# A change to a kernel

A Trainium2 kernel in raw Bass. Each change is traced through the code before it is run; then its result is given, and at the end why.

## The inputs

From the reference program:

~~~python
D_MODEL = 1024
BATCH = 1
SEQ = 256
DEPTH = 2
N_META = 16
Q_BLOCK = 128
ROPE_THETA = 500000.0
RMS_EPS = 1e-6
MLA_HEADS = 8
MLA_NOPE = 64
MLA_ROPE = 32
MLA_V = 64
MLA_Q_RANK = 384
MLA_KV_RANK = 256
DIFF_HEADS = 4
DIFF_DH = 64
DIFF_ROPE = DIFF_DH // 4
D_FF = -(-(8 * D_MODEL) // (3 * 256)) * 256
COL_Q_LAT = MLA_Q_RANK
COL_KV_LAT = MLA_KV_RANK
COL_K_ROPE = MLA_ROPE
COL_DIFF_Q = DIFF_HEADS * 2 * DIFF_DH
COL_DIFF_K = DIFF_HEADS * 2 * DIFF_DH
COL_DIFF_V = DIFF_HEADS * 2 * DIFF_DH
COL_GATE_A = D_MODEL
COL_GATE_B = D_MODEL
IN_COLS = COL_Q_LAT + COL_KV_LAT + COL_K_ROPE + COL_DIFF_Q + COL_DIFF_K + COL_DIFF_V + COL_GATE_A + COL_GATE_B
kernel_name = "hybrid_mla_diffattn_gated_block"
_drawn_inputs = setup_inputs
def setup_inputs(seed: int = 0) -> dict:
    key = jax.random.key(seed)
    ks = jax.random.split(key, 20)
    f32 = jnp.float32
    def w(k, shape, fan_in):
        return jax.random.normal(k, shape, f32) * (fan_in ** -0.5)
    def gain(k, shape):
        return 1.0 + 0.02 * jax.random.normal(k, shape, f32)
    return {
        "x": jax.random.normal(ks[0], (BATCH, SEQ, D_MODEL), f32),
        "meta_tokens": jax.random.normal(ks[1], (N_META, D_MODEL), f32),
        "norm_mix_pre": gain(ks[2], (DEPTH, D_MODEL)),
        "norm_mix_post": gain(ks[3], (DEPTH, D_MODEL)),
        "norm_ffn_pre": gain(ks[4], (DEPTH, D_MODEL)),
        "norm_ffn_post": gain(ks[5], (DEPTH, D_MODEL)),
        "w_in": w(ks[6], (DEPTH, D_MODEL, IN_COLS), D_MODEL),
        "mla_q_norm": gain(ks[7], (DEPTH, MLA_Q_RANK)),
        "mla_kv_norm": gain(ks[8], (DEPTH, MLA_KV_RANK)),
        "mla_w_uq": w(ks[9], (DEPTH, MLA_Q_RANK, MLA_HEADS * (MLA_NOPE + MLA_ROPE)), MLA_Q_RANK),
        "mla_w_ukv": w(ks[10], (DEPTH, MLA_KV_RANK, MLA_HEADS * (MLA_NOPE + MLA_V)), MLA_KV_RANK),
        "w_o_mla": w(ks[11], (DEPTH, MLA_HEADS * MLA_V, D_MODEL), MLA_HEADS * MLA_V),
        "diff_lambda": 0.1 * jax.random.normal(ks[12], (DEPTH, 4, DIFF_DH), f32),
        "diff_subln": gain(ks[13], (DEPTH, 2 * DIFF_DH)),
        "w_o_diff": w(ks[14], (DEPTH, DIFF_HEADS * 2 * DIFF_DH, D_MODEL), DIFF_HEADS * 2 * DIFF_DH),
        "w_out": w(ks[15], (DEPTH, D_MODEL, D_MODEL), D_MODEL),
        "w_gate_up": w(ks[16], (DEPTH, D_MODEL, 2 * D_FF), D_MODEL),
        "w_down": w(ks[17], (DEPTH, D_FF, D_MODEL), D_FF),
    }
def setup_inputs(seed=0):
    import zlib
    import numpy as np
    out = dict(_drawn_inputs(seed))
    spreads = {}
    factors = {'norm_ffn_post': 3.379,
     'mla_q_norm': 8.0,
     'mla_kv_norm': 7.302,
     'diff_lambda': 8.0,
     'diff_subln': 7.788}
    for name, (base, spread) in spreads.items():
        noise = np.random.default_rng([zlib.crc32(name.encode()), seed]).standard_normal(out[name].shape)
        drawn = base * np.exp(spread * noise) if base else spread * noise
        out[name] = __import__('jax').numpy.asarray(drawn.astype(out[name].dtype))
    for name, factor in factors.items():
        out[name] = (out[name] * factor).astype(out[name].dtype)
    return out
~~~

## The kernel

This version passes the check below. Parts that the changes do not touch are left out, as marked.

~~~python
import concourse.bass as bass
from concourse import mybir
from contextlib import ExitStack
import math
import numpy as np
P = 128
D_MODEL, SEQ, DEPTH, N_META = 1024, 256, 2, 16
TOK = SEQ + N_META
MLA_HEADS, NOPE, ROPE, MLA_V = 8, 64, 32, 64
Q_RANK, KV_RANK = 384, 256
DIFF_HEADS, DIFF_DH = 4, 64
DIFF_ROPE = DIFF_DH // 4
# ... lines 13 to 18 left out
KC = D_MODEL // P
QC, KVC = Q_RANK // P, KV_RANK // P
FC = D_FF // P
# ... lines 22 to 25 left out
SLOT = 8 * P
RING, RAW, AHEAD, BANKS = 8, 4, 6, 4
# ... lines 28 to 31 left out
B0, B1, A0, A1 = 0, 272, 272, 416
HEAD_SUMS = 448
E_COLS = A0 + 2 * P
T_A0, T_B0, T_A1, T_B1, T_B2 = 0, 128, 256, 272, 400
PT_COLS = 416
UNITS = DIFF_HEADS + MLA_HEADS
MAPS = 2 * DIFF_HEADS + MLA_HEADS
# ... lines 39 to 44 stand in the diff
    return u < DIFF_HEADS or (u - DIFF_HEADS) % 2 == 1
def token_chunks(t0):
    return [c for c in CH if c[0] >= t0]
NORMS = 7
PRE_MIX, NQ, NKV, NDIFF, POST_MIX, PRE_FFN, POST_FFN = range(NORMS)
PE_ADDS = {POST_MIX, POST_FFN, NORMS + POST_MIX, NORMS + POST_FFN}
LAST_NORM = NORMS * DEPTH - 1
CHUNKS = {PRE_MIX: KC, NQ: QC, NKV: KVC, POST_MIX: KC, PRE_FFN: KC, POST_FFN: KC}
ENDS = {"lat": [1] * 6, "dq": [1] * 4, "dk": [1] * 4, "dv": [1] * 4, "uq": [2, 2, 2], "ukv": [4, 4],
        "gate": [1] * 16, "oa": [2] * 4, "ob": [2] * 4, "out": [1] * 8, "gu": [1] * (2 * FC),
# ... lines 55 to 62 left out
GAIN_COLS = 80
FIRST = 4
X_PARTS = [(0, 1), (1, 2), (2, 4), (4, 6), (6, 8)]
X_OF = [0, 1, 2, 2, 3, 3, 4, 4]
PIECES = [(0, 1), (1, 2), (2, 3), (3, 4), (4, 6), (6, 8)]
# ... lines 68 to 74 left out
        self.slot, self.tile, self.name_of = {}, {}, []
# ... lines 76 to 91 left out
        self.emptied, counts = [], {}
# ... lines 93 to 96 left out
        self.bank, self.before = [], []
# ... lines 98 to 123 left out
def build_trunk(nc: bass.Bass, xT, x_rows, first_weights, weights, lam_in, consts, gain_rows, out):
    f32, f32r, bf16 = mybir.dt.float32, mybir.dt.float32r, mybir.dt.bfloat16
    ALU, ACT, AX = mybir.AluOpType, mybir.ActivationFunctionType, mybir.AxisListType
    plan = Plan()
    ctx = ExitStack()
    with ctx:
        base = -(-nc.sbuf_base // 32) * 32
        def place(at, tensors):
            made = []
            for name, shape, dt in tensors:
                size = int(np.prod(shape[1:])) * (2 if dt == bf16 else 4)
                made.append(nc.alloc_sbuf_tensor_at(name, shape, dt, offset=at))
                at += -(-size // 32) * 32
            return made, at
# ... lines 138 to 148 left out
        (head_rstd,), _ = place(base + 4 * ((RAW + 2 * RING) * SLOT + GAIN_COLS + 4 * KC * TOK + 6 * TOK), [("head_rstd", [P, DIFF_HEADS * TOK], f32)])
        (e_second,), _ = place(base + 4 * ((RAW + 2 * RING) * SLOT + GAIN_COLS + 4 * KC * TOK + 2 * TOK), [("e_second", [P, 2, A1], f32)])
# ... lines 151 to 153 left out
        lat_tmp_at = at - 4 * 3 * TOK
# ... lines 155 to 158 left out
        (q_t, dqk, v_tok, gates), at = place(att0, [
            ("q_t", [P, MLA_HEADS, TOK], f32), ("dqk_t", [P, 8, TOK], f32),
            ("v_tok", [P, 3, 1024], f32), ("gates", [P, 16, TOK], f32)])
        gates_last_at = at - 4 * TOK
        k_t = nc.alloc_sbuf_tensor_at("k_t", [P, MLA_HEADS, TOK], f32, offset=base + 4 * ((RAW + 2 * RING) * SLOT + GAIN_COLS + 3 * KC * TOK))
        lat_at = at
        (lat_hi, lat_lo), at = place(lat_at, [("lat_hi", [P, QC + KVC, TOK], f32r), ("lat_lo", [P, QC + KVC, TOK], f32r)])
        (e_t, pt, ptm), _ = place(lat_at, [("e_t", [P, 2, E_COLS], f32), ("pt", [P, 2, N_META + PT_COLS], f32), ("ptm", [P, UNITS, 16], f32)])
        assert _ <= at
        v_at = at
        (kv_t, dv_t), at = place(v_at, [("kv_t", [P, MLA_HEADS, TOK], f32), ("dv_t", [P, DIFF_HEADS, TOK], f32)])
        (am_hi, am_lo, od), _ = place(v_at, [("am_hi", [P, 4, TOK], f32r), ("am_lo", [P, 4, TOK], f32r),
# ... lines 171 to 176 stand in the diff
        q_rot = gates[:, 4:6, :]
        krope = dv_t[:, 0, :]
        (w_first,), _ = place(att0, [("w_first", [P, FIRST * SLOT], f32)])
        (x_tok, x_sq), _ = place(att0 + 4 * 16 * TOK, [("x_tok", [P, 3, D_MODEL], f32), ("x_sq", [P, 3, D_MODEL], f32)])
        dqk_at = att0 + 4 * MLA_HEADS * TOK
        (od_hi, od_lo), _ = place(dqk_at, [("od_hi", [P, 4, TOK], f32r), ("od_lo", [P, 4, TOK], f32r)])
        (ff_hi, ff_lo, gbuf, ubuf, sbuf_, pbuf), _ = place(att0, [
            ("ff_hi", [P, FC, TOK], f32r), ("ff_lo", [P, FC, TOK], f32r), ("gbuf", [P, 2, TOK], f32),
            ("ubuf", [P, 2, TOK], f32), ("sbuf", [P, 2, TOK], f32), ("pbuf", [P, 2, TOK], f32)])
        (gain_bc, r_tok), _ = place(_, [("gain_bc", [P, D_MODEL], f32), ("r_tok", [P, 2, D_MODEL], f32)])
        assert _ <= nc.sbuf_usable_end
        (o_tok, o_sq), _ = place(base + 4 * ((RAW + 2 * RING) * SLOT + GAIN_COLS + KC * TOK), [("o_tok", [P, 2, D_MODEL], f32), ("o_sq", [P, 2, D_MODEL], f32)])
# ... lines 189 to 217 left out
        ps = [ctx.enter_context(nc.psum_tensor(f"bank{i}", [P, 512], f32)) for i in range(8)]
        def sem(name):
            return ctx.enter_context(nc.semaphore(name))
        piece_in = [sem(f"piece_in{q}") for q in range(len(PIECES))]
        rows_in, row_squared = sem("rows_in"), sem("row_squared")
        piece_hi, piece_lo = sem("piece_hi"), sem("piece_lo")
        raw_in = [sem(f"raw_in{i}") for i in range(RAW)]
        x_in = [sem(f"x_in{q}") for q in range(5)]
        id_in, tables_in, mask_in, lam_loaded, out_done = (sem(n) for n in ("id_in", "tables_in", "mask_in", "lam_loaded", "out_done"))
        hi_ready, lo_ready = sem("hi_ready"), sem("lo_ready")
        pe_done, tile_free, act_free = sem("pe_done"), sem("tile_free"), sem("act_free")
        dve_step = sem("dve_step")
        warm_ready, const_ready, lam_ready, lam_exp = sem("warm_ready"), sem("const_ready"), sem("lam_ready"), sem("lam_exp")
        sq_ready, sq_added = sem("sq_ready"), sem("sq_added")
        norm_sum, norm_std, norm_rec, norm_bc, norm_ready = (sem(n) for n in ("norm_sum", "norm_std", "norm_rec", "norm_bc", "norm_ready"))
        r_ready, h_hi, h_lo = sem("r_ready"), sem("h_hi_ready"), sem("h_lo_ready")
        lat_ready_hi = sem("lat_hi_ready")
        rope_in, rope_done, kr_ready, kr_copied = sem("rope_in"), sem("rope_done"), sem("kr_ready"), sem("kr_copied")
        k_copied, q_placed = sem("k_copied"), sem("q_placed")
        v_ready, v_copied = sem("v_ready"), sem("v_copied")
        v_padded, probs_padded = sem("v_padded"), sem("probs_padded")
# ... lines 239 to 244 stand in the diff
        od_summed = sem("od_summed")
        od_squared, od_ready, od_hi_ready, od_lo_ready = sem("od_squared"), sem("od_ready"), sem("od_hi_ready"), sem("od_lo_ready")
        sig_ready, mix_ready, mix_hi, mix_lo = sem("sig_ready"), sem("mix_ready"), sem("mix_hi"), sem("mix_lo")
        gain_rows_in, r_turned, r_tok_ready = sem("gain_rows_in"), sem("r_turned"), sem("r_tok_ready")
        r_sent = sem("r_sent")
        o_done, o_summed, o_biased, o_rooted, o_scaled, o_inverse, o_ready = (
            sem(n) for n in ("o_done", "o_summed", "o_biased", "o_rooted", "o_scaled", "o_inverse", "o_ready"))
        silu_done, ff_prod, ff_hi_ready, ff_lo_ready = sem("silu_done"), sem("ff_prod"), sem("ff_hi_ready"), sem("ff_lo_ready")
# ... lines 253 to 255 left out
        def key_rotary_weights(n):
            raw = w_raw[:, n % RAW, 0:KC * ROPE].rearrange("p (k c) -> p k c", k=KC)
            return raw, w_hi[:, n % RING, 0:2 * KC * ROPE].rearrange("p (k c) -> p k c", k=KC)
        def bank_of(t):
            return plan.bank[t]
        def emptied(engine, t, more=0):
            by, count = plan.emptied[t]
            engine.wait_ge(act_free if by == "act" else tile_free, count + more)
        def head_blocks(l):
            return DIFF_HEADS * (TOK - T0(l)) // 32
        def maps_of(u):
# ... lines 267 to 272 stand in the diff
            return N_META if b >= 2 * DEPTH - 1 else 0
        @block.sync
        def _(sp):
            def load(n, width, i=None, per=0):
                m = n if i is None else n + per * i
                if n >= FIRST + RAW:
                    sp.wait_ge(lo_ready, m - RAW + 1)
                src = weights[bass.ds(m * P, P), 0:width] if i is not None else weights[m * P:(m + 1) * P, 0:width]
                sp.dma_start(w_raw[:, n % RAW, 0:width], src).then_inc(raw_in[n % RAW], 16)
            for i, (a, b) in enumerate(PIECES):
                if a in (0, 1, 2, 4, 6):
                    q = X_OF[a]
                    xs = slice(GAIN_COLS + a * TOK if a else 0, GAIN_COLS + X_PARTS[q][1] * TOK)
                    sp.dma_start(x_sb[:, xs], xT[:, xs]).then_inc(x_in[q], 16)
                if i >= 2:
                    ws = slice(FIRST * P * a, FIRST * P * b)
                    sp.dma_start(w_first[:, ws], first_weights[:, ws]).then_inc(piece_in[i], 16)
            load(4, SLOT)
            load(5, SLOT)
            load(6, SLOT)
            sp.dma_start(x_tok[:, 1:3, :], x_rows[:, D_MODEL:].rearrange("p (c d) -> p c d", c=2)).then_inc(rows_in, 16)
            sp.dma_start(x_tok[0:N_META, 0, :], x_rows[0:N_META, 0:D_MODEL]).then_inc(rows_in, 16)
            load(7, SLOT)
            sp.dma_start(cst[:, 0:P], consts[:, 0:P]).then_inc(id_in, 16)
            sp.dma_start(cst[:, P:], consts[:, 512:C_ALL]).then_inc(tables_in, 16)
            sp.dma_start(stage, consts[:, P:512 + P].rearrange("p (a b) -> p a b", a=2)[:, :, 0:256]).then_inc(mask_in, 16)
            sp.dma_start(lam_raw, lam_in).then_inc(lam_loaded, 16)
            first = FIRST + RAW
# ... lines 301 to 306 stand in the diff
                        load(first + j, SLOT, i, RING)
                for n in range(first + whole * RING, end):
                    load(n, SLOT)
                if l < DEPTH - 1:
                    with sp.Fori(0, KC // 2) as i:
                        for j in range(RING):
                            load(d0 + j, DOWN_SPLIT[j % 4] * P, i, RING)
                    first = d0 + 4 * KC
            sp.wait_ge(pe_done, plan.tile_done[plan.tile[DEPTH - 1, "out", KC - 1]])
            sp.dma_start(gain_bc[:, :], gain_rows).then_inc(gain_rows_in, 16)
            for c in range(2):
                for n in range(2):
                    cols = slice(n * HALF, (n + 1) * HALF)
                    sp.wait_ge(o_ready, 2 * c + n + 1)
                    sp.dma_start(out[c * P:(c + 1) * P, cols], o_tok[:, c, cols]).then_inc(out_done, 16)
            sp.wait_ge(out_done, 16 * 4)
        @block.scalar
        def _(act):
            def split(n, i=None, per=0):
# ... lines 326 to 328 left out
                act.wait_ge(raw_in[n % RAW], 16 * (n // RAW) + v)
                if n >= RING:
                    act.wait_ge(pe_done, plan.slot_done[n - RING] + u)
# ... lines 332 to 335 left out
                act.activation(w_hi[:, n % RING, :], w_raw[:, n % RAW, :], ACT.Copy).then_inc(hi_ready, 1)
# ... lines 337 to 347 left out
            def latent_root(K, bank, width, t0):
# ... lines 349 to 352 left out
                for c in range(n):
                    mm = act.activation(std[K % 2][:, c:c + 1], ps[bank][:, c:c + 1], ACT.Sqrt, bias=eps_h[:, c + 3 - n:c + 4 - n], scale=1.0 / width)
                mm.then_inc(norm_std, 1)
            def latent_eps(K):
                act.wait_ge(norm_std, K + 1)
                act.activation(eps_h, std[K % 2][:, 0:len(CH)], ACT.Square, scale=math.sqrt(EPS)).then_inc(eps_ready, 1)
            def latent(l, i):
                c0 = T0(l) if i < QC else 0
# ... lines 361 to 367 stand in the diff
            def root(K, bank, width, t0, heads=1, col=0):
                act.wait_ge(norm_sum, K)
                if K >= 2:
                    act.wait_ge(norm_rec, K - 1)
                n = heads * len(token_chunks(t0))
                act.activation(std[K % 2][:, 0:n], ps[bank][:, col:col + n], ACT.Sqrt, bias=eps, scale=1.0 / width).then_inc(norm_std, 1)
# ... lines 374 to 388 left out
            def piece_split(i):
                act.wait_ge(piece_in[i], 16)
                a, b = PIECES[i]
                ins = act.activation(w_hi[:, 0:FIRST, a * P:b * P], piece_of(w_first, a, b), ACT.Copy)
                if b == KC:
                    ins.then_inc(hi_ready, FIRST)
                else:
                    ins.then_inc(piece_hi, 1)
# ... lines 397 to 422 left out
            for l in range(DEPTH):
                t0, K0 = T0(l), NORMS * l
                S = lambda name, i=0: plan.slot[l, name, i]
                TL = lambda name, i=0: plan.tile[l, name, i]
# ... lines 427 to 442 left out
                act.activation(k_t[64:96, :, :], krope[64:96, None, :].to_broadcast([32, MLA_HEADS, TOK]), ACT.Copy).then_inc(kr_ready, 1)
                for n in range(S("dq") + 4, S("dk") + 4):
                    split(n + HI_AHEAD)
                for st, i in TURNS:
# ... lines 447 to 453 left out
                    if st == "ukv":
                        for h in range(4 * i, 4 * i + 4):
                            emptied(act, TL("ukv", h))
                            act.activation(k_t[0:64, h, :], kv_t[0:64, h, :], ACT.Copy).then_inc(k_copied, 1)
                def v_evac(g):
# ... lines 459 to 461 left out
                    for c, (a, b) in enumerate(KEYS):
                        n = b - a
                        if g == 0:
                            act.activation(v_tok[0:n, c, 0:512], ps[4 + c][0:n, :], ACT.Copy).then_inc(v_copied, 1)
# ... lines 466 to 471 stand in the diff
                            scale = DIFF_SCALE if u < DIFF_HEADS else pscale[:, part:part + 1]
                            last = act.activation(e[:, a:b], ps[bank][:, a:b], ACT.Exp, bias=mx[u % 2][:, s + part:s + part + 1],
                                                  scale=scale, accum_out=sm[u % 2][:, s + part:s + part + 1])
                        last.then_inc(exp_ready, 1)
                def hi_out(u):
                    if not ends_product(u):
                        return
                    act.wait_ge(pv_ready, PRODUCTS * l + products_to(u))
                    if u < DIFF_HEADS:
                        act.activation(od[:, u, t0:], ps[7][:, t0:TOK], ACT.Copy).then_inc(out_copied, 1)
# ... lines 482 to 488 stand in the diff
                    u = i - 4
                    if u < 0:
                        split(S("gate") + i + HI_AHEAD)
# ... lines 492 to 500 left out
                        elif l == 0:
                            act.wait_ge(meta_shift, 1)
                            act.activation(pm[:, 1, 0:128], pm[:, 0, 0:128], ACT.Exp, scale=pscale[0:16, 2:3])
                            act.activation(pm[:, 1, 128:256], pm[:, 0, 128:256], ACT.Exp, scale=DIFF_SCALE).then_inc(meta_exp, 1)
                        continue
# ... lines 506 to 513 stand in the diff
                        act.wait_ge(probs_padded, 1)
                        act.activation(ptm[0:16, :, :], ps[7][0:16, 256:256 + 16 * UNITS].rearrange("p (a b) -> p a b", a=UNITS), ACT.Copy).then_inc(meta_copied, 1)
                    if u == UNITS - 1:
                        act.activation(idle_act, eps, ACT.Sqrt)
                    if u == 5:
# ... lines 519 to 524 stand in the diff
                act.activation(head_std[:, 0:n], ps[6][:, HEAD_SUMS:HEAD_SUMS + n], ACT.Sqrt, bias=eps, scale=1.0 / (2 * DIFF_DH)).then_inc(norm_std, 1)
                hi_out(UNITS - 1)
                for q in range(4):
                    emptied(act, TL("gate") + 4 * q + 3)
# ... lines 529 to 531 left out
                for i in range(2, 4):
                    split(S("oa") + i + HI_AHEAD)
                    for d in range(2 * i - 4, 2 * i - 2):
                        act.wait_ge(od_ready, DIFF_HEADS * l + d + 1)
# ... lines 536 to 596 left out
            for k in range(FC):
# ... lines 598 to 601 left out
                elif 6 <= k < 14:
                    b = k - 6
                    act.wait_ge(r_sent, 16 * 4)
                    rows = r_tok[32 * (b % 4):32 * (b % 4) + 32, b // 4, :].rearrange("p (m j) -> p m j", j=32)
                    act.dma_start(rows, tokens[b]).then_inc(r_tok_ready, 16)
# ... lines 607 to 616 left out
        def _(pool):
# ... lines 618 to 638 left out
            for l in range(DEPTH):
# ... lines 640 to 647 left out
                pool.memset(v_tok[:, 2, :], 0.0).then_inc(v_padded, 1)
                pool.wait_ge(v_padded, l + 1)
                rope_add(l, 1, dqk[:, 0:4, t0:], rot["dq"][:, :, t0:])
                pool.wait_ge(pe_done, plan.tile_done[plan.tile[l, "ukv", MLA_HEADS - 1]])
                rope_add(l, 2, dqk[:, 4:8, :], rot["dk"])
                rope_add(l, 3, q_rot[:, :, t0:], rot["uq"][:, :, t0:])
                pool.wait_ge(rope_done, 4 * (l + 1))
                if l == 0:
                    pool.memset(ptm[:, :, :], 0.0)
# ... lines 657 to 666 stand in the diff
                    pool.tensor_tensor(od[:, d, t0:], head_rstd[:, d * w:(d + 1) * w], od[:, d, t0:], ALU.mult).then_inc(od_ready, 1)
                for m in range(KC):
                    emptied(pool, plan.tile[l, "ob", m])
                    pool.tensor_tensor(gates[:, 8 + m, t0:], gates[:, 8 + m, t0:], gates[:, m, t0:], ALU.add).then_inc(mix_ready, 1)
                sum_squares(K0 + POST_MIX, t0)
                sum_squares(K0 + PRE_FFN, t0)
                def product(j, i=None):
                    o = 0 if i is None else RING * i
# ... lines 675 to 680 left out
                    pool.tensor_tensor(pbuf[:, j % 2, t0:], sbuf_[:, j % 2, t0:], ubuf[:, j % 2, t0:], ALU.mult).then_inc(ff_prod, 1)
# ... lines 682 to 690 left out
        def _(dve):
            steps = [0]
            def step(ins):
                steps[0] += 1
                ins.then_inc(dve_step, 1)
                return steps[0]
            def after(v):
                dve.wait_ge(dve_step, v)
# ... lines 699 to 718 left out
            def evac(t, dst, factor, rows=slice(0, P), t0=0):
                dve.wait_ge(pe_done, plan.tile_done[t])
                dve.tensor_tensor(dst, ps[bank_of(t)][rows, t0:TOK], factor, ALU.mult).then_inc(tile_free, 1)
            def lo_part(b, c, g, l, t0):
                dve.wait_ge(h_hi, KC * b + c + 1)
                dve.scalar_tensor_tensor(out=hl[:, c, t0:], in0=r[:, c, t0:], scalar=gain[:, l, g + c:g + c + 1],
                                         in1=hh[:, c, t0:].bitcast(f32), op0=ALU.mult, op1=ALU.subtract).then_inc(h_lo, 1)
            def residual(b, K, gp, lp, t0):
                parts, made = (tres, rstd_q), {}
                def product(c):
                    if c >= 2:
                        dve.wait_ge(r_ready, KC * (b - 1) + c - 1)
                    ins = dve.scalar_tensor_tensor(out=parts[c % 2][:, t0:], in0=y[:, c, t0:], scalar=gain[:, lp, gp + c:gp + c + 1],
# ... lines 732 to 758 left out
            def piece_split(i):
# ... lines 760 to 764 left out
                ins = dve.tensor_tensor(w_lo[:, 0:FIRST, a * P:b * P], piece_of(w_first, a, b), w_hi[:, 0:FIRST, a * P:b * P].bitcast(f32), ALU.subtract)
# ... lines 766 to 795 left out
                emptied(dve, plan.tile[0, "ukv", MLA_HEADS - 1])
# ... lines 797 to 809 left out
            for l in range(DEPTH):
                t0, K0 = T0(l), NORMS * l
                S = lambda name, i=0: plan.slot[l, name, i]
                TL = lambda name, i=0: plan.tile[l, name, i]
# ... lines 814 to 841 left out
                def query_scales(K, n):
                    dve.wait_ge(norm_rec, K + 1)
                    col = rec[K % 2]
# ... lines 845 to 896 left out
                def gate(i):
                    evac(TL("gate") + i, gates[:, i, t0:], rstd_h[:, t0:], t0=t0)
                def negmax(u):
                    U = UNITS * l + u
                    if U >= 2:
                        dve.wait_ge(probs_ready, U - 1)
                    for m, (bank, _, s) in enumerate(maps_of(u)):
                        dve.wait_ge(scores_ready, MAPS * l + first_map(u) + m + 1)
                        dve.reduce_max(mx[u % 2][:, s:s + 1], ps[bank][:, B0:B1], AX.X)
                        v = step(dve.reduce_max(mx[u % 2][:, s + 1:s + 2], ps[bank][:, A0:A1], AX.X))
                        after(v)
                        if u < DIFF_HEADS:
                            dve.tensor_scalar(mx[u % 2][:, s:s + 2], mx[u % 2][:, s:s + 2], -DIFF_SCALE, None, ALU.mult).then_inc(negmax_ready, 1)
                        else:
                            dve.tensor_tensor(mx[u % 2][:, s:s + 2], mx[u % 2][:, s:s + 2], nscale, ALU.mult).then_inc(negmax_ready, 1)
                def probs(u):
                    M = MAPS * l + first_map(u)
                    s = sm[u % 2]
                    e = maps_of(u)[0][1]
# ... lines 916 to 925 stand in the diff
                    v = step(dve.reciprocal(s[:, 2:4], s[:, 2:4]))
                    after(v)
                    v = step(dve.tensor_scalar(s[:, 2:4], s[:, 2:4], neglam[:, l:l + 1], None, ALU.mult))
                    after(v)
                    for part, (a, b), done in ((1, (A0, A1), probs_first), (0, (B0, B1), probs_ready)):
                        dve.scalar_tensor_tensor(out=e[:, a:b], in0=e_second[:, u % 2, a:b], scalar=s[:, 2 + part:3 + part],
                                                 in1=e[:, a:b], op0=ALU.mult, op1=ALU.add).then_inc(done, 1)
                def out_part(u):
                    if u >= DIFF_HEADS and ends_product(u):
                        k = (u - DIFF_HEADS) // 2
                        dve.wait_ge(out_hi, MLA_HEADS // 2 * l + k + 1)
                        dve.tensor_tensor(am_lo[:, k, t0:], ps[7][:, t0:TOK], am_hi[:, k, t0:].bitcast(f32),
                                          ALU.subtract).then_inc(out_copied, 1)
                for i in range(16):
                    u = i - 4
                    if u < 0:
# ... lines 942 to 946 left out
                        if i == 3 and l == 0:
# ... lines 948 to 959 left out
                            after(v)
                            v = step(dve.tensor_tensor(m3(pm[:, 2, :]), m3(pm[:, 1, :]), mxm[:, :, None].to_broadcast([16, 16, 16]), ALU.mult))
                            after(v)
# ... lines 963 to 965 left out
                        gate(i)
                        continue
                    if u:
# ... lines 969 to 976 stand in the diff
                        dve.wait_ge(od_squared, l + 1)
                        dve.tensor_reduce(head_part[:, 0:n], od_sq[:, 0:32 * n].rearrange("p (b j) -> p b j", j=32), AX.X, ALU.add, apply_transpose=True).then_inc(od_summed, 1)
                K = K0 + NDIFF
                n = head_blocks(l)
                dve.wait_ge(norm_std, K + 1)
# ... lines 982 to 987 stand in the diff
                        dve.wait_ge(sig_ready, 4 * l + m // 4 + 1)
                    evac(TL("oa") + m, gates[:, m, t0:], gates[:, m, t0:], t0=t0)
                    if m in (4, 5):
                        for d in (2 * m - 8, 2 * m - 7):
                            dve.wait_ge(od_hi_ready, DIFF_HEADS * l + d + 1)
                            dve.scalar_tensor_tensor(out=od_lo[:, d, t0:], in0=od[:, d, t0:], scalar=gsub[:, l:l + 1],
                                                     in1=od_hi[:, d, t0:].bitcast(f32), op0=ALU.mult, op1=ALU.subtract).then_inc(od_lo_ready, 1)
# ... lines 995 to 1026 left out
                def pair(j, i=None, first=False):
# ... lines 1028 to 1033 left out
                    for k, buf in ((0, gbuf), (1, ubuf)):
# ... lines 1035 to 1037 left out
                        dve.tensor_tensor(buf[:, j % 2, t0:], ps[bank_of(t + k + (0 if i is None else RING))][:, t0:TOK], rstd_h[:, t0:], ALU.mult).then_inc(tile_free, 1)
# ... lines 1039 to 1042 left out
                    if l == DEPTH - 1 and i is None and j >= 2:
                        for c in (2 * j - 4, 2 * j - 3):
                            dve.transpose(turned[:, c::KC, :], r[:, c, N_META:].rearrange("p (b i) -> p b i", i=32)).then_inc(r_turned, 1)
# ... lines 1046 to 1086 left out
        def _(pe):
# ... lines 1088 to 1100 left out
            def tile(t, n, at, width, src, t0, i=None, per=0, inside=None):
                bank_free(t, i, per)
                for k, (a, b) in enumerate(src):
                    if inside and k in inside:
                        inside[k]()
                    mm = block(t, n, at + k * width, width, a, b, t0, k == 0, k == len(src) - 1, ahead=0 if i is None else per)
                mm.then_inc(pe_done, 1)
            def first_tiles(tiles, ready):
# ... lines 1109 to 1111 left out
                hi_sem, lo_sem, base = ready
                def low(k):
                    pe.wait_ge(lo_sem, base + k + 1)
                    for t, n, src, t0 in tiles:
                        mm = pe.matmul(ps[bank_of(t)][:, t0:TOK], w_hi[:, n % RING, k * P:(k + 1) * P], src[k][1],
# ... lines 1117 to 1128 left out
            def start_tiles(src):
                for i, (a, b) in enumerate(PIECES):
# ... lines 1131 to 1146 left out
                    for k in range(a, b):
                        for t in range(FIRST):
                            mm = pe.matmul(ps[t][:, :TOK], w_lo[:, t, k * P:(k + 1) * P], src[k][0], start=False, stop=k == KC - 1)
                            if k == KC - 1:
                                mm.then_inc(pe_done, 1)
            def key_rotary_tile(t, n, src):
                bank_free(t)
                pe.matmul(ps[bank_of(t)][0:2 * ROPE, 0:TOK], w_hi[:, n % RING, 0:2 * ROPE], src[0][0], start=True, stop=False)
                for k, (x_hi, x_lo) in enumerate(src):
                    at = 2 * ROPE * k
                    pe.matmul(ps[bank_of(t)][0:ROPE, 0:TOK], w_hi[:, n % RING, at:at + ROPE], x_lo, start=False, stop=False)
                    if k:
                        mm = pe.matmul(ps[bank_of(t)][0:2 * ROPE, 0:TOK], w_hi[:, n % RING, at:at + 2 * ROPE], x_hi, start=False, stop=k == KC - 1)
                mm.then_inc(pe_done, 1)
            def first_spread():
                pe.wait_ge(id_in, 16)
                pe.wait_ge(norm_rec, 1)
                for c, (a, _) in enumerate(CH):
                    mm = pe.transpose(ps[7][:, 64 + a:64 + a + P], rec[0][:, c:c + 1].to_broadcast([P, P]), ident)
                mm.then_inc(norm_bc, 1)
            def sums(a, bank, col, srcs, count=True, last_ready=None):
                chunks = token_chunks(a)
                for s, src in enumerate(srcs):
                    if s:
                        last_ready()
                    for c, (t_a, _) in enumerate(chunks):
                        last = s == len(srcs) - 1 and c == len(chunks) - 1
                        mm = pe.matmul(ps[bank][:, col + c:col + c + 1], src[:, t_a:t_a + P], ones, start=s == 0 and c == 0, stop=last)
# ... lines 1175 to 1184 left out
            def spread(K, bank, t0, col=0, count=True):
                for c, (a, _) in enumerate(token_chunks(t0)):
                    mm = pe.transpose(ps[bank][:, 64 + a:64 + a + P], rec[K % 2][:, col + c:col + c + 1].to_broadcast([P, P]), ident)
# ... lines 1188 to 1202 left out
            for l in range(DEPTH):
                t0, K0 = T0(l), NORMS * l
                S = lambda name, i=0: plan.slot[l, name, i]
                TL = lambda name, i=0: plan.tile[l, name, i]
# ... lines 1207 to 1245 left out
                            tile(TL("ukv", h), n, (h % 4) * KVC * P, P, kvsrc, 0)
                def v_transposes(g):
# ... lines 1248 to 1255 left out
                    for c, (a, b) in enumerate(KEYS):
                        for s in range(4):
                            if g == 0:
                                mm = pe.transpose(ps[4 + c][0:b - a, s * P:(s + 1) * P], dv_t[:, s, a:b], ident)
                            else:
                                mm = pe.transpose(ps[4 + c][0:b - a, s * MLA_V:(s + 1) * MLA_V], kv_t[NOPE:, 4 * (g - 1) + s, a:b], ident[NOPE:, NOPE:])
                    mm.then_inc(v_ready, 1)
# ... lines 1263 to 1267 left out
                def keys_ready():
# ... lines 1269 to 1271 left out
                    pe.wait_ge(k_copied, MLA_HEADS * (l + 1))
                def meta_rows():
# ... lines 1274 to 1276 left out
                    for m, (q, k) in enumerate(maps):
                        mm = pe.matmul(ps[7][0:16, 16 * m:16 * m + 16], q, k[:, 0:16], start=False, stop=m == 15)
                        if m == 11:
                            mm.then_inc(meta_half, 1)
                            pe.wait_ge(meta_half, 1)
                    mm.then_inc(meta_scores, 1)
                def meta_transposes():
                    pe.wait_ge(meta_probs, 1)
                    for u in range(UNITS):
                        m = 8 + u if u < DIFF_HEADS else u - DIFF_HEADS
                        mm = pe.matmul(ps[7][0:16, 256 + 16 * u:272 + 16 * u], pm[:, 2, 16 * m:16 * m + 16], ident[0:16, 0:16],
                                       start=True, stop=True)
                    mm.then_inc(meta_pt, 1)
# ... lines 1290 to 1308 left out
                def transposes(u):
                    if u < DIFF_HEADS:
                        pe.wait_ge(probs_first, DIFF_HEADS * l + u + 1)
                    else:
# ... lines 1313 to 1318 stand in the diff
                            pe.wait_ge(probs_ready, UNITS * l + u + 1)
# ... lines 1320 to 1328 stand in the diff
                        pe.wait_ge(meta_placed, u + 1)
                    if u < DIFF_HEADS:
                        parts = [(u, 0, P, P * u)]
                    else:
                        col = P * (DIFF_HEADS + (u - DIFF_HEADS) // 2)
# ... lines 1334 to 1344 stand in the diff
                    inside = None
                    if u == -1:
                        inside = {4: first_scores}
                    elif u == 0 and l == 0:
                        inside = {2: meta_transposes}
                    slot_ready(S("gate") + i)
                    tile(TL("gate") + i, S("gate") + i, 0, P, late, t0, inside=inside)
# ... lines 1352 to 1362 stand in the diff
                            keys_ready()
                            if l == 0:
                                pe.wait_ge(const_ready, 2)
                                meta_rows()
                def first_output_tiles(src):
                    def chunk(m, k):
                        mm = block(TL("oa") + m, S("oa") + m // 2, (m % 2 * 4 + k) * P, P, *src[k], t0, k == 0, k == 3)
                        if k == 3:
                            mm.then_inc(pe_done, 1)
                    def heads_ready(k):
                        pe.wait_ge(out_copied, PRODUCTS * l + DIFF_HEADS + k + 1)
# ... lines 1374 to 1388 left out
                def two_half_tiles(st, src, chunk_ready):
# ... lines 1390 to 1392 left out
                    for k in range(4):
                        chunk_ready(k)
                        for m in range(2):
                            mm = block(TL(st) + m, S(st), (m * 4 + k) * P, P, *src[k], t0, k == 0, k == 3)
                            if k == 3:
                                mm.then_inc(pe_done, 1)
# ... lines 1399 to 1405 left out
                two_half_tiles("ob", src, lambda k: pe.wait_ge(od_lo_ready, DIFF_HEADS * l + k + 1))
# ... lines 1407 to 1427 left out
                for m in range(KC):
# ... lines 1429 to 1431 left out
                    for j, cnt in enumerate(DOWN_SPLIT):
                        n = d0 + 4 * m + j
                        slot_ready(n)
                        for q in range(cnt):
                            if m == 0:
                                pe.wait_ge(ff_lo_ready, FC * l + k + 1)
                            mm = block(t, n, q * P, P, ff_hi[:, k, t0:], ff_lo[:, k, t0:], t0, k == 0, k == FC - 1)
# ... lines 1439 to 1442 left out
            def part(k, c, n):
                at, n0 = N_META + P * c, (d0 + k) % RING
# ... lines 1445 to 1453 left out
            for k in range(FC - TAIL):
                slot_ready(d0 + k)
                pe.wait_ge(ff_lo_ready, FC * (DEPTH - 1) + k + 1)
                for c in range(2):
                    for n in range(2):
                        mm = part(k, c, n)
                mm.then_inc(pe_done, 1)
            for k in range(FC - TAIL, FC):
                slot_ready(d0 + k)
                pe.wait_ge(ff_lo_ready, FC * (DEPTH - 1) + k + 1)
                for n in range(2):
                    mm = part(k, 0, n)
                    if k == FC - 1:
                        mm.then_inc(o_done, 1)
            for n in range(2):
                for k in range(FC - TAIL, FC):
                    mm = part(k, 1, n)
# ... lines 1471 to 1492 left out
def pack_weights(w_in, w_uq, w_ukv, w_oa, w_ob, w_out, w_gu, w_down):
    plan = Plan()
# ... lines 1495 to 1498 left out
    def put(n, parts):
        at = 0
# ... lines 1501 to 1503 left out
    for l in range(DEPTH):
        S = lambda name, i=0: plan.slot[l, name, i]
# ... lines 1506 to 1515 left out
        for h in range(MLA_HEADS):
            at = (h % 4) * KVC * P
# ... lines 1518 to 1538 left out
def kernel(x, meta_tokens, norm_mix_pre, norm_mix_post, norm_ffn_pre, norm_ffn_post, w_in, mla_q_norm,
# ... lines 1540 to 1556 left out
    first = packed[0:FIRST * P].reshape(FIRST, P, SLOT)
    first = np.concatenate([first[:, :, a * P:b * P].transpose(1, 0, 2).reshape(P, -1) for a, b in PIECES], axis=1)
# ... lines 1559 to 1562 left out
    ins = [nc.dram_tensor(k, v.shape, f32, kind="ExternalInput").ap() for k, v in arrays.items()]
# ... lines 1564 to 1567 left out
~~~

## The check

Each version is built for the chip and then run in the instruction-level simulator with its race detector on. The run must end, and the outputs must be finite and agree with the reference within bounds. A version can fail by a data race, a semaphore race, a deadlock, NaN or inf, wrong values, a read of memory that it has not written, or a refusal by the build. The simulator fills memory that was never written with NaN and refuses most reads of bytes that still belong to an earlier tile. The race detector takes semaphore waits and drains, with what follows from them, as order. Queue order serves between TensorE's matmuls and transposes, except in the row-tile case below; on another engine it does not order a compute instruction's write after an earlier compute instruction's read, whatever the distance. It also counts as data races, when nothing orders them, two engines on one PSUM bank and 32-partition quadrant, reads included; two matmuls from different row tiles of one tiling mode into one bank and quadrant; and two Pool instructions in which different Q7 cores both read or both write the same 16 partitions, the cores being counted from each operand's start partition. A wait on an engine's compute instruction covers its earlier compute instructions. Most reads of SBUF or PSUM bytes last written under another tensor's name are refused, padding included.

## Change 1, to the kernel above

~~~diff
--- before.py
+++ after.py
@@ -39,6 +39,12 @@
 PRODUCTS = DIFF_HEADS + MLA_HEADS // 2
 def first_map(u):
     return 2 * u if u < DIFF_HEADS else u + DIFF_HEADS
+MOVED = range(DIFF_HEADS, UNITS - 2)
+MOVES = 4
+def moved_to(l, u):
+    return len(MOVED) * l + u - MOVED[0] + 1
+def turned_to(l, u):
+    return (UNITS - len(MOVED)) * l + (u if u < MOVED[0] else u - len(MOVED)) + 1
 def products_to(u):
     return u + 1 if u < DIFF_HEADS else DIFF_HEADS + (u - DIFF_HEADS) // 2 + 1
 def ends_product(u):
@@ -171,6 +177,11 @@
                                              ("od", [P, DIFF_HEADS, TOK], f32)])
         assert _ <= at
         (b_t,), at = place(at, [("b_t", [P, 4, TOK], f32)])
+        (pt_a,), _ = place(base + 4 * ((RAW + 2 * RING) * SLOT + GAIN_COLS + 4 * KC * TOK + 6 * TOK), [("pt_a", [P, 2, N_META + PT_COLS], f32)])
+        (pt_b0,), _ = place(lat_at + 4 * (2 * E_COLS + 2 * (N_META + PT_COLS) + 16 * UNITS), [("pt_b0", [P, N_META + PT_COLS], f32)])
+        assert _ <= lat_at + 4 * 10 * TOK
+        (pt_b1,), _ = place(lat_tmp_at + 4 * TOK, [("pt_b1", [P, N_META + PT_COLS], f32)])
+        moved = nc.dram_tensor("moved", (DEPTH * len(MOVED) * A1, P), f32).ap()
         (pm,), _ = place(lat_tmp_at, [("pm", [16, 3, 256], f32)])
         (maskmb,), _ = place(gates_last_at, [("maskmb", [16, 256], bf16)])
         rot = {"dq": b_t, "dk": gates[:, 8:12, :], "uq": gates[:, 6:8, :]}
@@ -239,6 +250,7 @@
         meta_half, meta_scores, meta_shift, meta_exp = (sem(n) for n in ("meta_half", "meta_scores", "meta_shift", "meta_exp"))
         meta_probs, meta_pt, meta_copied, meta_placed = sem("meta_probs"), sem("meta_pt"), sem("meta_copied"), sem("meta_placed")
         probs_first = sem("probs_first")
+        probs_turned, probs_sent, probs_landed, edges_padded = sem("probs_turned"), sem("probs_sent"), sem("probs_landed"), sem("edges_padded")
         scores_ready, negmax_ready, exp_ready, probs_ready = (sem(n) for n in ("scores_ready", "negmax_ready", "exp_ready", "probs_ready"))
         pt_ready, pt_copied, pv_ready, out_hi, out_copied = (sem(n) for n in ("pt_ready", "pt_copied", "pv_ready", "out_hi", "out_copied"))
         eps_ready = sem("eps_ready")
@@ -267,6 +279,12 @@
             if u < DIFF_HEADS:
                 return [(4, e_t[:, u % 2, :], 0), (5, e_second[:, u % 2, :], 2)]
             return [(4 + u % 2, e_t[:, u % 2, :], 0)]
+        def probs_of(u):
+            if u not in MOVED:
+                return pt[:, u % 2, :]
+            return pt_a[:, u % 2, :] if (u - MOVED[0]) // 2 % 2 == 0 else (pt_b0, pt_b1)[u % 2][:, :]
+        def moved_rows(l, u):
+            return moved[(moved_to(l, u) - 1) * A1:moved_to(l, u) * A1, :]
         def T0(l):
             return 0 if l < DEPTH - 1 else N_META
         def boundary_from(b):
@@ -301,6 +319,34 @@
             for l in range(DEPTH):
                 d0 = plan.slot[l, "down", 0]
                 end = d0 if l < DEPTH - 1 else plan.slots
+                def send_probs(u):
+                    sp.wait_ge(probs_turned, moved_to(l, u))
+                    to = moved_rows(l, u).rearrange("(b k) q -> k b q", k=32)
+                    for g in range(4):
+                        sp.dma_start(to[:, :, 32 * g:32 * g + 32], e_second[32 * g:32 * g + 32, u % 2, :].rearrange("p (b q) -> p b q", q=32)).then_inc(probs_sent, 16)
+                def fetch_probs(u):
+                    if u == MOVED[0]:
+                        sp.wait_ge(edges_padded, l + 1)
+                    if u >= MOVED[0] + 4:
+                        sp.wait_ge(pv_ready, PRODUCTS * l + products_to(u - 4))
+                    sp.wait_ge(probs_sent, 16 * MOVES * moved_to(l, u))
+                    p, rows = probs_of(u), moved_rows(l, u)
+                    sp.dma_start(p[:, N_META + T_B0:].rearrange("p (c q) -> p c q", c=2)[:, :, 0:P], rows[B0:B0 + 2 * P, :].rearrange("(c k) q -> k c q", c=2)).then_inc(probs_landed, 16)
+                    sp.dma_start(p[:, N_META + T_A0:N_META + T_A0 + P], rows[A0:A0 + P, :]).then_inc(probs_landed, 16)
+                    for at, row in ((T_A1, A0 + P), (T_B2, B0 + 2 * P)):
+                        sp.dma_start(p[0:16, N_META + at:N_META + at + 16], rows[row:row + 16, P - 16:]).then_inc(probs_landed, 16)
+                at = plan.slot[l, "gate", 14] + MOVED[0]
+                whole = (at - first) // RING
+                with sp.Fori(0, whole) as i:
+                    for j in range(RING):
+                        load(first + j, SLOT, i, RING)
+                for n in range(first + whole * RING, at):
+                    load(n, SLOT)
+                for u in MOVED:
+                    load(at + u - MOVED[0], SLOT)
+                    send_probs(u)
+                    fetch_probs(u)
+                first = at + len(MOVED)
                 whole = (end - first) // RING
                 with sp.Fori(0, whole) as i:
                     for j in range(RING):
@@ -361,7 +407,8 @@
                 t, K = plan.tile[l, "lat", i], NORMS * l + (NQ if i < QC else NKV)
                 act.wait_ge(pe_done, plan.tile_done[t])
                 if l and i == 0:
-                    act.wait_ge(pt_ready, UNITS * l)
+                    act.wait_ge(pt_ready, turned_to(0, UNITS - 1))
+                    act.wait_ge(probs_landed, 16 * MOVES * moved_to(0, MOVED[-1]))
                 square(K, i if i < QC else i - QC, ps[bank_of(t)][:, c0:TOK], c0)
                 act.activation(lat_hi[:, i, c0:], ps[bank_of(t)][:, c0:TOK], ACT.Copy,
                                scale=gain[:, l, G_Q + i:G_Q + i + 1]).then_inc(lat_ready_hi, 1)
@@ -466,6 +513,8 @@
                         else:
                             act.activation(v_tok[0:n, c, 512 + 256 * (g - 1):768 + 256 * (g - 1)], ps[4 + c][0:n, 0:256], ACT.Copy).then_inc(v_copied, 1)
                 def exps(u):
+                    if u - 2 in MOVED:
+                        act.wait_ge(probs_turned, moved_to(l, u - 2))
                     for m, (bank, e, s) in enumerate(maps_of(u)):
                         act.wait_ge(negmax_ready, MAPS * l + first_map(u) + m + 1)
                         for part, (a, b) in enumerate(((B0, B1), (A0, A1))):
@@ -482,7 +531,9 @@
                         return
                     act.activation(am_hi[:, (u - DIFF_HEADS) // 2, t0:], ps[7][:, t0:TOK], ACT.Copy).then_inc(out_hi, 1)
                 def pt_evac(u):
-                    act.wait_ge(pt_ready, UNITS * l + u + 1)
+                    if u in MOVED:
+                        return
+                    act.wait_ge(pt_ready, turned_to(l, u))
                     b = u % 2
                     act.activation(pt[:, b, N_META:], ps[6][:, 0:PT_COLS], ACT.Copy).then_inc(pt_copied, 1)
                 for i in range(16):
@@ -506,8 +557,10 @@
                     exps(u)
                     if u >= 1:
                         pt_evac(u - 1)
-                    if u >= 2:
+                    if 2 <= u < DIFF_HEADS + 2:
                         hi_out(u - 2)
+                    elif u - 3 in MOVED:
+                        hi_out(u - 3)
                     split(S("gate") + i + HI_AHEAD)
                     if u == 0 and l == 0:
                         act.wait_ge(meta_pt, 1)
@@ -519,6 +572,7 @@
                         act.wait_ge(out_copied, PRODUCTS * l + DIFF_HEADS)
                         w = TOK - t0
                         act.activation(od_sq[:, 0:DIFF_HEADS * w].rearrange("p (a b) -> p a b", a=DIFF_HEADS), od[:, :, t0:], ACT.Square).then_inc(od_squared, 1)
+                hi_out(MOVED[-1])
                 pt_evac(UNITS - 1)
                 act.wait_ge(norm_sum, K0 + NDIFF)
                 n = head_blocks(l)
@@ -657,10 +711,18 @@
                 pool.memset(e_t[:, :, A1:E_COLS], 0.0).then_inc(probs_padded, 1)
                 if l == 0:
                     pool.wait_ge(meta_copied, 1)
+                else:
+                    emptied(pool, plan.tile[l, "ukv", MLA_HEADS - 1])
+                for p in (probs_of(MOVED[0]), probs_of(MOVED[1]), pt_b0, pt_b1):
+                    ins = pool.memset(p[:, N_META + T_A1:].rearrange("p (c q) -> p c q", q=16)[:, ::(T_B2 - T_A1) // 16, :], 0.0)
+                ins.then_inc(edges_padded, 1)
+                if l == 0:
                     for u in range(UNITS):
-                        if u >= 2:
-                            pool.wait_ge(pv_ready, products_to(u - 2))
-                        pool.tensor_copy(pt[:, u % 2, 0:N_META], ptm[:, u, :]).then_inc(meta_placed, 1)
+                        if u - (2 if u not in MOVED else 4) in (0, 1, 4, 5):
+                            pool.wait_ge(pv_ready, products_to(u - (2 if u not in MOVED else 4)))
+                        if u >= UNITS - 2:
+                            pool.wait_ge(pv_ready, DIFF_HEADS)
+                        pool.tensor_copy(probs_of(u)[:, 0:N_META], ptm[:, u, :]).then_inc(meta_placed, 1)
                 pool.wait_ge(norm_bc, K0 + NDIFF + 1)
                 for d in range(DIFF_HEADS):
                     w = TOK - t0
@@ -916,10 +978,16 @@
                     dve.wait_ge(exp_ready, M + 1)
                     v = step(dve.reciprocal(s[:, 0:2], s[:, 0:2]))
                     after(v)
-                    step(dve.tensor_scalar(e[:, B0:B1], e[:, B0:B1], s[:, 0:1], None, ALU.mult))
+                    v = step(dve.tensor_scalar(e[:, B0:B1], e[:, B0:B1], s[:, 0:1], None, ALU.mult))
                     ins = dve.tensor_scalar(e[:, A0:A1], e[:, A0:A1], s[:, 1:2], None, ALU.mult)
                     if u >= DIFF_HEADS:
                         ins.then_inc(probs_ready, 1)
+                        if u in MOVED:
+                            after(v)
+                            dve.wait_ge(probs_ready, UNITS * l + u + 1)
+                            if u - 2 in MOVED:
+                                dve.wait_ge(probs_sent, 16 * MOVES * moved_to(l, u - 2))
+                            dve.transpose(e_second[:, u % 2, :], e[:, 0:A1]).then_inc(probs_turned, 1)
                         return
                     step(ins)
                     dve.wait_ge(exp_ready, M + 2)
@@ -969,8 +1037,8 @@
                         negmax(u)
                     split(S("gate") + i + AHEAD)
                     probs(u)
-                    if u >= 2:
-                        out_part(u - 2)
+                    if u - 3 in MOVED:
+                        out_part(u - 3)
                     gate(i)
                     if u == 6:
                         n = head_blocks(l)
@@ -982,6 +1050,7 @@
                 dve.reciprocal(head_rec[:, 0:n], head_std[:, 0:n]).then_inc(norm_rec, 1)
                 dve.wait_ge(norm_rec, K + 1)
                 dve.transpose(head_rstd[:, 0:32 * n].rearrange("p (b j) -> p b j", j=32), head_rec[:, 0:n, None].to_broadcast([P, n, 32])).then_inc(norm_bc, 1)
+                out_part(MOVED[-1])
                 out_part(UNITS - 1)
                 for m in range(KC):
                     if m % 4 == 0:
@@ -1313,6 +1382,8 @@
                         pe.wait_ge(probs_ready, UNITS * l + u + 1)
                     if u == 0:
                         pe.wait_ge(probs_padded, l + 1)
+                    else:
+                        pe.wait_ge(pt_copied, turned_to(l, u) - 1)
                     e = maps_of(u)[0][1]
                     for end, src in ((T_A1 + 16, A0 + P), (T_A0 + P, A0), (T_B2 + 16, B0 + 2 * P), (T_B0 + P, B0), (T_B1 + P, B0 + P)):
                         if u < DIFF_HEADS and end == T_B2 + 16:
@@ -1320,9 +1391,10 @@
                         mm = pe.transpose(ps[6][:, end - P:end], e[:, src:src + P], ident)
                     mm.then_inc(pt_ready, 1)
                 def pv(u):
-                    pe.wait_ge(pt_copied, UNITS * l + u + 1)
-                    if not ends_product(u):
-                        return
+                    if u in MOVED:
+                        pe.wait_ge(probs_landed, 16 * MOVES * moved_to(l, u))
+                    else:
+                        pe.wait_ge(pt_copied, turned_to(l, u))
                     if l or u:
                         pe.wait_ge(out_copied, PRODUCTS * l + products_to(u) - 1)
                     if l == 0:
@@ -1334,11 +1406,11 @@
                         parts = [(u - 1, 0, MLA_V, col), (u, MLA_V, P, col + MLA_V)]
                     first_at = 0 if l == 0 else N_META
                     for unit, a, b, col in parts:
-                        pe.matmul(ps[7][a:b, first_at:TOK], v_tok[:, 0, col:col + b - a], pt[:, unit % 2, first_at:N_META + T_A1], start=True, stop=False)
+                        pe.matmul(ps[7][a:b, first_at:TOK], v_tok[:, 0, col:col + b - a], probs_of(unit)[:, first_at:N_META + T_A1], start=True, stop=False)
                     for unit, a, b, col in parts:
-                        pe.matmul(ps[7][a:b, 128:TOK], v_tok[:, 1, col:col + b - a], pt[:, unit % 2, N_META + T_A1:N_META + T_B2], start=False, stop=False)
+                        pe.matmul(ps[7][a:b, 128:TOK], v_tok[:, 1, col:col + b - a], probs_of(unit)[:, N_META + T_A1:N_META + T_B2], start=False, stop=False)
                     for unit, a, b, col in parts:
-                        mm = pe.matmul(ps[7][a:b, 256:TOK], v_tok[:, 2, col:col + b - a], pt[:, unit % 2, N_META + T_B2:], start=False, stop=True)
+                        mm = pe.matmul(ps[7][a:b, 256:TOK], v_tok[:, 2, col:col + b - a], probs_of(unit)[:, N_META + T_B2:], start=False, stop=True)
                     mm.then_inc(pv_ready, 1)
                 for i in range(16):
                     u = i - 4
@@ -1352,11 +1424,14 @@
                     if u >= 0:
                         if u < UNITS - 1:
                             scores(u + 1)
-                        if u:
+                        if 0 < u <= DIFF_HEADS:
                             pv(u - 1)
+                        elif u - 2 in MOVED and ends_product(u - 2):
+                            pv(u - 2)
                         if u == UNITS - 2:
                             head_sums()
-                        transposes(u)
+                        if u not in MOVED:
+                            transposes(u)
                     elif i < 3:
                         v_transposes(i)
                         if i == 2:
~~~

### Trace

Step 1. The hunks in order.
- Helpers: `MOVED = range(DIFF_HEADS, UNITS - 2)` is units 4..9, `MOVES = 4`. `moved_to(l,u)` is 6l+u-3. `turned_to` counts units 0..3, 10, 11 as 1..6 per layer.
- Buffers: `pt_a` over the `head_rstd` bytes, `pt_b0` behind `ptm`, `pt_b1` at `lat_tmp_at + 4*TOK`, DRAM `moved` with 2*6*416 rows of 128.
- Semaphores: `probs_turned`, `probs_sent`, `probs_landed`, `edges_padded`.
- `probs_of`, `moved_rows`: which buffer and which DRAM rows belong to a unit.
- SP: `send_probs`, `fetch_probs`, with the load loop split around them.
- ACT: latent waits, `exps` wait, `pt_evac` skipping moved units, later `hi_out`.
- Pool: edge memsets, new waits in the `meta_placed` loop.
- DVE: the transpose into `e_second`, later `out_part`.
- PE: `pt_copied` wait in `transposes`, new waits in `pv`, `pv(u - 2)`, no PE transposes for moved units.

Step 2. Is the layout through DRAM right? `dve.transpose` works on 32x32 blocks, so `e_second[32g+k, 32b+q] = e[32g+q, 32b+k]`. The send puts that at row 32b+k, column 32g+q, with 13 blocks for 416 columns. That is the full transpose. The fetch of `p[:, N_META + T_B0:]` has 288 columns, two halves of 144, and takes 128 of each: T_B0 = 128 and 128+144 = 272 = T_B1. The edges take rows 400..415 and 256..271, columns 112..127, into T_A1 and T_B2. These are the columns that the old PE transposes left visible. The values fit.

Step 3. Edge padding: from column 272 there are 160 columns, ten groups of 16, and `::9` picks groups 0 and 9, which are T_A1 and T_B2. Partitions 16..127 there are thus zero, and `edges_padded` is awaited before the first fetch. In layer 0, columns 0:16 come from the `meta_placed` copies, while layer 1 starts its reads at `N_META`. Every byte that `pv` reads has a writer under its own name.

Step 4. Does `pt_b1` overwrite live `pm` data? `pm` spans floats 0..767 and `pt_b1` 272..703 of that place. The Pool memset follows `pool.wait_ge(meta_copied, 1)`, which ACT gives after `meta_pt`, itself after PE's reads of `pm[:, 2, :]`. Closed. `pt_b0` covers floats 2112..2543 of the latent area of 2720; in layer 1 the wait on the last `ukv` tile precedes its memset.

Step 5. Does the `head_rstd` write hit `pt_a` while `pv(9)` reads it? `head_sums` is issued before `pv(9)`, so `norm_sum` does not help. However, ACT runs `hi_out(MOVED[-1])`, which waits for `pv_ready` of unit 9, before the `head_std` activation that raises `norm_std`, and DVE waits on `norm_std`. Ordered. The placement of `od_sq` is in left-out lines, so an overlap with `e_second` or `pt_a` cannot be checked.

Step 6. Reuse of `e_t` and `e_second`. `exps(6)` waits `probs_turned` of unit 4, which covers the transpose's read of `e_t`. The transpose of unit 6 waits `probs_sent` 64 for unit 4. Before unit 4, DVE's own reads for unit 2 fall under its `probs_ready` wait. Both the just-written halves of `e` are awaited, through `after(v)` and `probs_ready`.

Step 7. Deadlock. SP's load at u is slot gate+u+14 and asks for `lo_ready` gate+u+11, which is DVE's split in iteration u, before `probs(u)`. `fetch_probs(8)` waits for `pv(5)`, issued by PE at u = 7. `pv(7)` at u = 9 wants `out_part(5)`, in DVE's u = 8. The Pool copy for u = 8 waits `products_to(4)` = 5, and `pv(5)` needs only `meta_placed` 6. No cycle shows.

Step 8. `probs_sent` by hand. `send_probs(4)` makes four DMAs, 64 in all, and SP itself waits 64 in `fetch_probs(4)` before `send_probs(5)`. Every later send follows a wait for the earlier total, so no threshold can be met by mixed increments.

Step 9. `probs_landed` by hand. Each fetch adds 4*16 = 64. PE waits only for ending units: `pv(5)` for 128, `pv(7)` for 256, `pv(9)` for 384. Does anything hold `fetch_probs(6)` back until 128 has been reached? Its waits are `probs_sent` 192 and, through `send_probs(6)`, `probs_turned` 3. There is no `pv_ready` wait, because `if u >= MOVED[0] + 4` starts at 8. No line on SP waits for `probs_landed`.

Step 10. Could an indirect chain order it? `probs_turned` 3 comes from DVE after `exps(6)`, which needs `scores(6)`. PE issues `scores(6)` at u = 5, two iterations before the `pv(5)` wait at u = 7. The DVE wait for unit 6 is on `probs_sent` 64, sends only. `load(at + 2)` waits for a weight split. None follows landing of units 4 and 5. So the fetches of 4, 5 and 6 may be in flight together.

Step 11. Does SP queue order help? The Trainium skill's DMA page says that completion is not FIFO per issuing engine, and that two DMAs in flight sharing one semaphore let a later DMA's early engine completions fill the count for an earlier one. Here the two-edge fetch touches 16 partitions and the others 128, with 16 engines finishing independently. Thus 128 can be made from part of unit 6's increments while unit 5's rows are still missing in `pt_a`.

Step 12. The same at the next place: `fetch_probs(8)` waits for `pv(5)` only, so its increments can meet the 256 of `pv(7)` while unit 7's fetch has not landed. The 384 of `pv(9)` is the layer's total, so it and the ACT wait in layer 1 are exact.

Step 13. PE's remaining waits: `transposes(10)` wants `pt_copied` 4 and `pv(11)` wants 6, each from one engine in order. `ps[6]` and `ps[7]` keep their handshakes.

Step 14. Weighing. Layout, padding and buffer reuse hold on the printed lines, and no cycle was found. The unclosed fault is the shared `probs_landed`: the wait for 128 in `pv(5)` can be met by increments of `fetch_probs(6)`. It is first met in layer 0, and no line orders those increments against the wait. The stale read that could follow is a consequence of the same count. The forecast is a report of a semaphore race on `probs_landed`.

Verdict before the run: it fails with a semaphore race (chance of passing: 8 in 100).

### Result

The version passed the check.

## Why change 1 passed

A near version failed with a data race:

~~~text
PsumBankConflict: PSUM bank conflict (core 0): PE WRITE(bank6) and the earlier Activation READ(bank6) both use PSUM bank 6, partitions 0-31, and nothing orders them: the earlier instruction is Activation instruction #157 and engine PE is only synchronized with Activation instructions through #156.
Prior Instruction I-1102 : ACT Activation wait:S[pt_ready]>=5 out=[dt.float32@pt_80_set+16:[[864, 128], [1, 416]]] in=[dt.float32@bank6_set:[[512, 128], [1, 416]], 0, 1, 0] func=ActivationFunctionType.Copy  update:S[pt_copied]++1
[cut]
~~~

From that version to this one:

~~~diff
--- before.py
+++ after.py
@@ -1383,4 +1383,6 @@
                     if u == 0:
                         pe.wait_ge(probs_padded, l + 1)
+                    else:
+                        pe.wait_ge(pt_copied, turned_to(l, u) - 1)
                     e = maps_of(u)[0][1]
                     for end, src in ((T_A1 + 16, A0 + P), (T_A0 + P, A0), (T_B2 + 16, B0 + 2 * P), (T_B0 + P, B0), (T_B1 + P, B0 + P)):
~~~

The tightest place is PSUM bank 6. `transposes(u)` writes `ps[6]` and `pt_evac(u)` reads it on the Activation engine. In the passing kernel `pv(u)` waited for `pt_copied` before its `if not ends_product(u)` return. So `pv(10)`, called before `transposes(11)`, protected unit 10. The change skips that call: before `transposes(11)` PE now runs `pv(9)`, which waits on `probs_landed`, `out_copied` and `meta_placed`, not on `pt_copied`.

The added `pe.wait_ge(pt_copied, turned_to(l, u) - 1)` restores the order. In layer 0, `turned_to(0, 10)` is 5 and `turned_to(0, 11)` is 6, so `transposes(11)` waits for 5. The near version lacks just that `else` and its wait. Its message shows an Activation read of bank 6 waiting for `pt_ready` 5, which is `pt_evac(10)`. The PE write is cut off; it is likely `transposes(11)`. The rule, two engines on one bank and quadrant, is in the check and the PSUM page.

The shared `probs_landed` was not reported. Likely the checker takes `sp`'s wait on the sends of unit 6 as covering the fetches of units 4 and 5, issued earlier on the same queue. The order comes through `probs_sent`: `sp` issues `send_probs(6)` after the fetches of units 4 and 5, and `fetch_probs(6)` waits for that send with 192. The DMA page denies FIFO completion in general, so the number of engines that the send uses matters on the chip, where this was not run.

The trace in hindsight. Steps 10 to 12, and step 14 which rests on them, went wrong. The counts hold: 64 per fetch, `pv(5)` waits for 128, and `fetch_probs(6)` has no wait on `probs_landed`. But step 10 says that no wait follows the landing of units 4 and 5, and step 12 that `fetch_probs(8)` waits for `pv(5)` only. Both pass over the wait on `probs_sent` in `fetch_probs`, which is for sends that `sp` issued after the earlier fetches. All those fetches are issued by `sp`, on the same queue as the sends. By the DMA page an increment lands only after every earlier write of its SDMA engine, and by its rule for k a send of 32 partitions uses all 16 engines. So by that page too the wait for 192 covers the fetches of units 4 and 5, and step 11's mixed count cannot arise.

Step 13 reaches a true conclusion, but it leaves out the wait in `transposes(11)` that makes it true. It closed bank 6 with "keep their handshakes" and listed `transposes(10)` and `pv(11)`, but not `transposes(11)`. There the removed wait in `pv` had to be replaced. Comparing the old unconditional `pt_copied` wait with the new `u - 2 in MOVED` call would have shown that only the added `else` orders unit 10's read.

To carry over. When a change skips calls that carried a wait, find for each skipped wait the later write it protected and the new line that replaces it. Judge DMAs that share a semaphore by the checker's stated rule and by the DMA page separately.
